# A change to a kernel

A Trainium2 kernel in raw Bass. Each change is traced through the code before it is run; then its result is given, and at the end why.

## The inputs

From the reference program:

~~~python
D_MODEL = 1024
BATCH = 1
SEQ = 512
DEPTH = 1
D_MIX = D_MODEL
N_DN_HEADS = 4
DN_HEAD_DIM = 128
D_DN = N_DN_HEADS * DN_HEAD_DIM
CONV_K = 4
CHUNK = 64
POOL_WINDOWS = (2, 4, 8, 16)
N_POOL_GROUPS = len(POOL_WINDOWS)
D_POOL = D_MIX - D_DN
POOL_GROUP_DIM = D_POOL // N_POOL_GROUPS
D_IN_PROJ = 4 * D_DN + 2 * N_DN_HEADS + D_POOL
SPLITS = (3 * D_DN, 4 * D_DN, 4 * D_DN + N_DN_HEADS, 4 * D_DN + 2 * N_DN_HEADS)
N_EXPERTS = 32
TOP_K = 4
D_EXPERT = D_MODEL
SWIGLU_LIMIT = 7.0
SWIGLU_ALPHA = 1.702
MOE_BLOCK = 256
RMS_EPS = 1e-6
L2_EPS = 1e-6
kernel_name = 'hybrid_deltanet_pool_moe_block'
_drawn_inputs = setup_inputs
def setup_inputs(seed: int = 0) -> dict:
    key = jax.random.key(seed)
    ks = jax.random.split(key, 18)
    L = DEPTH
    f32 = jnp.float32
    def nrm(k, shape, scale):
        return jax.random.normal(k, shape, f32) * scale
    x = nrm(ks[0], (BATCH, SEQ, D_MODEL), 1.0)
    attn_norm_w = 1.0 + nrm(ks[1], (L, D_MODEL), 0.02)
    w_in = nrm(ks[2], (L, D_MODEL, D_IN_PROJ), D_MODEL ** -0.5)
    conv_w = nrm(ks[3], (L, CONV_K, 3 * D_DN), CONV_K ** -0.5)
    a_log = jnp.log(jax.random.uniform(ks[4], (L, N_DN_HEADS), f32, 1.0, 16.0))
    dt = jnp.exp(jax.random.uniform(ks[5], (L, N_DN_HEADS), f32, math.log(1e-3), math.log(1e-1)))
    dt_bias = dt + jnp.log(-jnp.expm1(-dt))
    dn_norm_w = 1.0 + nrm(ks[6], (L, DN_HEAD_DIM), 0.02)
    pool_w = nrm(ks[7], (L, N_POOL_GROUPS, POOL_GROUP_DIM, POOL_GROUP_DIM), POOL_GROUP_DIM ** -0.5)
    pool_scale = 1.0 + nrm(ks[8], (L, D_POOL), 0.1)
    w_out = nrm(ks[9], (L, D_MIX, D_MODEL), D_MIX ** -0.5)
    ffn_norm_w = 1.0 + nrm(ks[10], (L, D_MODEL), 0.02)
    w_router = nrm(ks[11], (L, D_MODEL, N_EXPERTS), D_MODEL ** -0.5)
    b_router = nrm(ks[12], (L, N_EXPERTS), 0.01)
    w_gate_up = nrm(ks[13], (L, N_EXPERTS, D_MODEL, 2 * D_EXPERT), D_MODEL ** -0.5)
    b_gate_up = nrm(ks[14], (L, N_EXPERTS, 2 * D_EXPERT), 0.01)
    w_down = nrm(ks[15], (L, N_EXPERTS, D_EXPERT, D_MODEL), D_EXPERT ** -0.5)
    b_down = nrm(ks[16], (L, N_EXPERTS, D_MODEL), 0.01)
    final_norm_w = 1.0 + nrm(ks[17], (D_MODEL,), 0.02)
    return {'x': x, 'attn_norm_w': attn_norm_w, 'w_in': w_in, 'conv_w': conv_w,
            'a_log': a_log, 'dt_bias': dt_bias, 'dn_norm_w': dn_norm_w,
            'pool_w': pool_w, 'pool_scale': pool_scale, 'w_out': w_out,
            'ffn_norm_w': ffn_norm_w, 'w_router': w_router, 'b_router': b_router,
            'w_gate_up': w_gate_up, 'b_gate_up': b_gate_up, 'w_down': w_down,
            'b_down': b_down, 'final_norm_w': final_norm_w}
def setup_inputs(seed=0):
    import zlib
    import numpy as np
    out = dict(_drawn_inputs(seed))
    spreads = {}
    factors = {'b_gate_up': 8.0, 'b_down': 8.0, 'final_norm_w': 2.871}
    for name, (base, spread) in spreads.items():
        noise = np.random.default_rng([zlib.crc32(name.encode()), seed]).standard_normal(out[name].shape)
        drawn = base * np.exp(spread * noise) if base else spread * noise
        out[name] = __import__('jax').numpy.asarray(drawn.astype(out[name].dtype))
    for name, factor in factors.items():
        out[name] = (out[name] * factor).astype(out[name].dtype)
    return out
~~~

## The kernel

This version passes the check below. Parts that the changes do not touch are left out, as marked.

~~~python
import math
from contextlib import ExitStack
import concourse.bass as bass
from concourse import mybir
F32, I32, U32, BF16 = mybir.dt.float32, mybir.dt.int32, mybir.dt.uint32, mybir.dt.bfloat16
ALU, ACT, AX = mybir.AluOpType, mybir.ActivationFunctionType, mybir.AxisListType
P = 128
D = 1024
T = 512
TB = T // P
KD = D // P
H = 4
CONV = 4
CH = 64
NCH = T // CH
NC = 2 * NCH
WINDOWS = (2, 4, 8, 16)
PAD = max(WINDOWS)
NQKV = 3 * H
E, TOPK = 32, 4
SLOTS = 32
Q = P // SLOTS
# ... lines 23 to 28 left out
UNIT = 2 * D
# ... lines 30 to 34 left out
def moe_block(nc, x, attn_norm_w, w_in, conv_w, a_log, dt_bias, dn_norm_w, pool_w, pool_scale, w_out,
# ... lines 36 to 38 left out
    with ctx:
        def sb(name, shape, dt=F32):
            return ctx.enter_context(nc.sbuf_tensor(name, shape, dt))
        def sem(name):
            return ctx.enter_context(nc.semaphore(name))
        ring = sb("ring", [P, RING * UNIT])
        late = ring[:, EARLY * UNIT:]
        def room(at, *dims):
            n = 1
            for d in dims:
                n *= d
            flat = late[:, at:at + n]
            if len(dims) == 2:
                return flat.rearrange("p (a b) -> p a b", a=dims[0])
            if len(dims) == 3:
                return flat.rearrange("p (a b c) -> p a b c", a=dims[0], b=dims[1])
            return flat
# ... lines 56 to 61 left out
        h2 = room(8192, TB, D)
# ... lines 63 to 65 left out
        sqq = room(20480, H, T)
        VTOK = room(20480, NC, P)
        wout = room(14336, KD, D)
        pbuf = room(22528, 4, PAD + T)
        KTOK = room(24640, NC, P)
# ... lines 71 to 77 stand in the diff
        STs = ring[:, UNIT + 1024:UNIT + 1536].rearrange("p (a b d) -> p a b d", a=2, b=2)
        DIAG = ring[:, UNIT + 1536:2 * UNIT].rearrange("p (c f) -> p c f", c=4)
        X0, HOMES = 16, 18
        xs = ring[:, X0 * UNIT:HOMES * UNIT].rearrange("p (b d) -> p b d", b=TB)
        taken = [HOMES * UNIT]
        def early(*dims, dt=F32):
            n = math.prod(dims) // (2 if dt == BF16 else 1)
            v = ring[:, taken[0]:taken[0] + n]
            taken[0] += n
            assert taken[0] <= RING * UNIT
            v = v if dt == F32 else v.bitcast(dt)
            names = "abc"[:len(dims)]
            return v if len(dims) == 1 else v.rearrange(f"p ({' '.join(names)}) -> p {' '.join(names)}",
                                                        **dict(zip(names, dims)))
        hbuf = sb("hbuf", [P, KD * T])
        hT = hbuf[:, :].rearrange("p (k t) -> p k t", k=KD)
        cat = sb("cat", [P, KD * T])
        catT = cat[:, :].rearrange("p (k t) -> p k t", k=KD)
        xdiag = cat[:, 0:TB * P].rearrange("p (b i) -> p b i", b=TB)
# ... lines 97 to 103 stand in the diff
        cz, identC, negC = [aux[:, 1408 + CH * i:1472 + CH * i] for i in range(3)]
        below, above = [aux[:, 1600 + CH * i:1664 + CH * i] for i in range(2)]
        poolw = aux[:, 1792:].rearrange("p (g c) -> p g c", g=4)
        h2p = [v.bitcast(BF16).rearrange("p (b d) -> p b d", b=TB) for v in (
            hbuf[:, 0:TB * D // 2], hbuf[:, TB * D // 2:], aux[:, 0:TB * D // 2])]
        cst = early(8, P)
        ident, ones, same, lowS, causal, later, first, second = [cst[:, i, :] for i in range(8)]
        E3 = sb("E3", [96, SLOTS], BF16)
        iotas = room(27712, 3, CH).bitcast(I32)
# ... lines 113 to 121 stand in the diff
        gcs = early(4, NC)
        gex = early(4, NC)
        nk = early(3, NC)
        kcs = aux[:, 1728:1792].rearrange("p (n c) -> p n c", n=4)
        nq = early(NC)
        wrt = early(KD, E)
        wba = early(KD, SLOTS)
        S4 = early(SLOTS)
        so = early(3, NC)
        bch = sb("bch", [P, 2, 2])
        bcr = sb("bcr", [P, 2 * H + E])
        shared = early(2 * (PAD + T))
        pool_t = shared[:, :].rearrange("p (a b) -> p a b", a=2)
        fnw = shared[:, 0:D]
        bias3 = cat[0:96, 0:3 * D // 2].bitcast(BF16)
        icnt = early(PAD)
        lgs = early(TB, E)
        v8 = early(TB, 8)
        i8 = early(TB, 8, dt=U32)
        tk = early(4, TB, TOPK)
        oh, ohw = [room(26624 + 512 * i, TB * E, TOPK).rearrange("p (b e) k -> p b e k", b=TB) for i in range(2)]
        maskf, chn = room(27648, TB, E), room(28096, TB, E)
        nbi = early(E, dt=I32)
        nbf = early(4, E)
# ... lines 146 to 148 left out
        rank = sb("rank", [P, TB, E])
# ... lines 150 to 155 left out
        first_hot = aux[:, 2048:2304].bitcast(BF16).rearrange("p (b q s) -> p b q s", b=TB, q=Q)
        first_n = sb("first_n", [1, 1], I32)
        hot = cat[:, 1536:1792].bitcast(BF16).rearrange("p (b q s) -> p b q s", b=TB, q=Q)
# ... lines 159 to 170 left out
        ps = ctx.enter_context(nc.psum_tensor("ps", [P, 8, 512], F32))
        def bank(b, a=None):
            v = ps[:, b, :]
            return v.rearrange("p (a b) -> p a b", a=a) if a else v
# ... lines 175 to 178 left out
        def bc(v, n, at):
            return v.unsqueeze(at).to_broadcast([*v.shape[:at], n, *v.shape[at:]])
        x_in = [sem(f"x_in{i}") for i in range(TB)]
        par_in, wba_in, bc_in, pool_router_in, fnw_in, wout_in, braw_in = [sem(n) for n in (
            "par_in", "wba_in", "bc_in", "pool_router_in", "fnw_in", "wout_in", "braw_in")]
        win_in = [sem(f"win_in{i}") for i in range(3)]
        slot_in = [sem(f"slot_in{i}") for i in range(RING)]
        y_in = [sem(f"y_in{i}") for i in range(TB)]
        iota_ok, const_ok, lvl_ok, pool_step, pool_mix, bias_ok = [sem(n) for n in (
            "iota_ok", "const_ok", "lvl_ok", "pool_step", "pool_mix", "bias_ok")]
        std_ok, xdiag_ok, pcol_ps, pcol_ok, xt_ps, ht_ok, hraw_ok, rrow_ps = [sem(n) for n in (
            "std_ok", "xdiag_ok", "pcol_ps", "pcol_ok", "xt_ps", "ht_ok", "hraw_ok", "rrow_ps")]
        proj_ps, tap_ok, conv_ok, silu_ok, ba_ps, dve_step = [sem(n) for n in (
            "proj_ps", "tap_ok", "conv_ok", "silu_ok", "ba_ps", "dve_step")]
        gin_ok, gexp_in, gln_in, g_ok, gcum_ps, gcs_ok, gex_ok, spread_ok = [sem(n) for n in (
            "gin_ok", "gexp_in", "gln_in", "g_ok", "gcum_ps", "gcs_ok", "gex_ok", "spread_ok")]
        prep_ps, ktok_ps, vtok_ps = [sem(n) for n in (
            "prep_ps", "ktok_ps", "vtok_ps")]
        dx_ok, dexp_ok, nk_ok, rt_ok, rr_ok, ktok_ok, tr0_ok, tm_ok = [sem(n) for n in (
            "dx_ok", "dexp_ok", "nk_ok", "rt_ok", "rr_ok", "ktok_ok", "tr0_ok", "tm_ok")]
        qkt_ok, sqq_ok, nq_ok, vtok_ok, y_ps, ym_ok, tr_ps, tr_ok, trkv_ok = [sem(n) for n in (
            "qkt_ok", "sqq_ok", "nq_ok", "vtok_ok", "y_ps", "ym_ok", "tr_ps", "tr_ok", "trkv_ok")]
        u_ps, u_ok, w_ps, w_ok, kdn_ok, ws_ps, vn_ok, su_ps, st_ok, o_ps, o_ok = [sem(n) for n in (
            "u_ps", "u_ok", "w_ps", "w_ok", "kdn_ok", "ws_ps", "vn_ok", "su_ps", "st_ok", "o_ps", "o_ok")]
        intra_ok, osq_ok, oms_ok, ort_ok, diag_ok, dtr_ps, cat_ok = [sem(n) for n in (
# ... lines 204 to 211 stand in the diff
            "info_step", "slot_ok", "seld_ok", "sel_step", "hot_ok", "gat_ps", "idx_ps", "gu_half", "xgt_ok")]
        gub_used, w_used, gc_ok, uc_step, sg_ok, act_ok, actt_ok, dnb_used, ys_ok, scattered, rowi_ok = [sem(n) for n in (
            "gub_used", "w_used", "gc_ok", "uc_step", "sg_ok", "act_ok", "actt_ok", "dnb_used", "ys_ok",
# ... lines 215 to 222 stand in the diff
            def link(ins):
                n[0] += 1
                ins.then_inc(s, 1)
                eng.wait_ge(s, start + n[0])
# ... lines 227 to 239 left out
        y_pairs = pair_rows.rearrange("(t k q) c -> t (k q c)", k=TOPK, q=Q)
        n_conv = CONV - 1
        LEVELS = 5
        bias_rows = (x1_rows[0:96, :].rearrange("r c -> (r c)"), x1_rows[96:144, :].rearrange("r c -> (r c)"))
        x1_quarters = x1_rows.rearrange("t (q c) -> (t q) c", q=Q)
# ... lines 245 to 250 stand in the diff
            return ps[:, b:b + 2, :].rearrange("p a (c f) -> p (a c) f", f=f)
        def group(a):
            return slice(NC // 2 * a, NC // 2 * (a + 1))
        def colb(v, n):
            return bc(v, n, 2)
# ... lines 256 to 258 left out
        def _(sp):
            for b in range(TB):
                sp.dma_start(xs[:, b, :], x[0, b * P:(b + 1) * P, :]).then_inc(x_in[b], 16)
# ... lines 262 to 266 left out
            sp.dma_start(wba[:, :, :], w_in_v[:, :, C_BA:C_BA + SLOTS]).then_inc(wba_in, 16)
            load_piece(1)
            sp.dma_start(bcr[:, 0:H], dt_bias.to_broadcast([P, H])).then_inc(bc_in, 16)
            sp.dma_start(bcr[:, H:2 * H], a_log.to_broadcast([P, H])).then_inc(bc_in, 16)
            sp.dma_start(bcr[:, 2 * H:], b_router.to_broadcast([P, E])).then_inc(bc_in, 16)
# ... lines 272 to 274 left out
            sp.dma_start(poolw[:, :, :], pool_w[0].rearrange("g c d -> c g d")).then_inc(pool_router_in, 16)
            sp.dma_start(wrt[:, :, :], w_router[0].rearrange("(k p) e -> p k e", p=P)).then_inc(pool_router_in, 16)
# ... lines 277 to 282 left out
            for i in range(3):
                sp.dma_start(bias_rows[0].rearrange("(n p c) -> n p c", n=3, p=P)[i], bias_part[:, i, 0:256]).then_inc(bias_out, 16)
                sp.dma_start(bias_rows[1].rearrange("(n p c) -> n p c", n=3, p=P)[i], bias_part[:, i, 256:]).then_inc(bias_out, 16)
            sp.wait_ge(const_ok, 8)
            for n in range(4, 10):
                sp.wait_ge(proj_ps, 2 * (n - 2))
                load_piece(n)
                if n < 4 + TB:
                    sp.dma_start(y_pairs[(n - 4) * P:(n - 3) * P, :].rearrange("t (k c) -> t k c", k=TOPK),
                                 bc(zeros, TOPK, 1)).then_inc(zeroed, 16)
# ... lines 293 to 297 left out
            sp.dma_start(fnw, ffn_norm_w.to_broadcast([P, D])).then_inc(fnw_in, 16)
            load_unit(1, 1, 13)
            sp.wait_ge(ws_ps, NCH - 1)
            load_unit(0, 4, 4)
            sp.wait_ge(o_ps, NCH)
# ... lines 303 to 308 left out
            sp.wait_ge(op_ps, 2 * TB)
            sp.wait_ge(bias_out, 6 * 16)
            sp.dma_start(cat[0:96, 0:1024], bias_rows[0].rearrange("(r c) -> r c", r=96)).then_inc(bias_home, 16)
# ... lines 312 to 324 stand in the diff
            for n in range(X0, HOMES):
                load_unit(n // NU, n % NU, n)
            sp.wait_ge(tab_ok, 1)
            sp.wait_ge(gi_ok, 1)
# ... lines 329 to 350 left out
            sp.dma_start(fnw, final_norm_w.rearrange("(a n) -> a n", a=1).to_broadcast([P, D])).then_inc(fnw_in, 16)
            sp.wait_ge(scattered, blocks * 16)
            for b in range(TB):
                sp.dma_start(xs[:, b, :], x1_rows[b * P:(b + 1) * P, :]).then_inc(x_in[b], 16)
            for b in range(TB):
                sp.wait_ge(fin_o, b + 1)
                sp.dma_start(out[0, b * P:(b + 1) * P, :], xs[:, b, :]).then_inc(stored, 16)
            sp.wait_ge(stored, 16 * (TB + 1))
        @block.gpsimd
        def _(pool):
# ... lines 361 to 365 left out
            G.iota(iotaf[:, :], pattern=[[1, T + SLOTS]], base=0, channel_multiplier=0, **imprecise).then_inc(iota_ok, 1)
# ... lines 367 to 369 left out
            G.memset(epsc[:, 0:1], RMS_EPS).then_inc(const_ok, 1)
            G.memset(epsc[:, 1:2], L2_EPS).then_inc(const_ok, 1)
# ... lines 372 to 419 left out
            G.tensor_tensor(NG, mask(negC, NC), colb(gcs[:, 0], CH), ALU.subtract).then_inc(spread_ok, 1)
# ... lines 421 to 423 left out
            for g, w in enumerate(WINDOWS):
# ... lines 425 to 430 left out
                link(G.tensor_scalar(catT[:, H + g, :], src[:, PAD:], 1.0 / w, None, ALU.mult))
                link(G.tensor_tensor(catT[:, H + g, :], catT[:, H + g, :], pbuf[:, g, PAD:], ALU.subtract))
                link(G.tensor_tensor(src[:, PAD:PAD + w], src[:, PAD:PAD + w], icnt[:, 0:w], ALU.mult))
                G.tensor_tensor(catT[:, H + g, 0:w], src[:, PAD:PAD + w], pbuf[:, g, PAD:PAD + w],
# ... lines 435 to 452 stand in the diff
            pool.wait_ge(top_ok, 2)
            over_choices(bc(tk[:, 3], E, 2), gi[:, :, :, 0])
            for n in range(3):
# ... lines 456 to 459 left out
                else:
                    ins.then_inc(gi_ok, 1)
# ... lines 462 to 482 left out
        def _(act):
            A = nc.scalar.activation
# ... lines 485 to 487 left out
            def param(row, n, src):
                act.dma_start(prow[row:row + n, :], src).then_inc(par_in, 16)
            param(NANW, KD, attn_norm_w.rearrange("l (k p) -> (l k) p", p=P))
# ... lines 491 to 496 stand in the diff
                act.wait_ge(x_in[b], 16)
                link(A(junk, xs[:, b, :], ACT.Square, accum_out=sm[:, b:b + 1]))
                A(sm[:, 4 + b:5 + b], sm[:, b:b + 1], ACT.Sqrt, scale=1.0 / D, bias=epsc[:, 0:1]).then_inc(std_ok, 1)
            act.wait_ge(pcol_ok, 1)
            for k in range(2, KD):
                act.wait_ge(xt_ps, k + 1)
                A(hT[:, k, :], bank(k if k < KD - 1 else 2), ACT.Copy, scale=pcol[:, NANW + k:NANW + k + 1]).then_inc(hraw_ok, 1)
            def tap(m):
                n = tap_of(m)
                act.wait_ge(proj_ps, m + 1)
                A(cbuf[m % 2], bank(m % 2), ACT.Copy,
                  scale=pcol[:, NCV + n_conv * NQKV + n:NCV + n_conv * NQKV + n + 1]).then_inc(tap_ok, 1)
            def silu(m):
                act.wait_ge(conv_ok, m + 1)
                A(qkv[:, tap_of(m), :], cbuf[m % 2], ACT.Silu).then_inc(silu_ok, 1)
            def keep_pool(g):
                act.wait_ge(proj_ps, NQKV + g + 1)
                A(pbuf[:, g, PAD:], bank((NQKV + g) % 2), ACT.Copy).then_inc(silu_ok, 1)
            def silu_z(h):
                act.wait_ge(proj_ps, NQKV + H + h + 1)
                A(zs[:, h, :], bank((NQKV + H + h) % 2), ACT.Silu).then_inc(silu_ok, 1)
            def keep_k_tokens(a):
                act.wait_ge(ktok_ps, a + 1)
                for i in range(2):
                    c = NC // 2 * a + 4 * i
                    A(KTOK[:, c:c + 4], bank(6 + i, 4), ACT.Copy).then_inc(ktok_ok, 1)
            def keep_v_tokens(a):
                act.wait_ge(vtok_ps, a + 1)
                for i in range(2):
                    c = NC // 2 * a + 4 * i
                    A(VTOK[:, c:c + 4], bank(6 + i, 4), ACT.Copy).then_inc(vtok_ok, 1)
            def keep_inverse(s, a):
                act.wait_ge(tr_ps, 2 * s + a + 1)
                A(TR[:, group(a)], bank(3 + 2 * a, 8), ACT.Copy, scale=-1.0).then_inc(tr_ok, 1)
            def keep_u(a):
                act.wait_ge(u_ps, a + 1)
                for i in range(2):
                    c = NC // 2 * a + 4 * i
                    A(UU[:, c:c + 4], bank((2, 6)[a] + i, 4), ACT.Copy).then_inc(u_ok, 1)
            def keep_w(a):
                act.wait_ge(w_ps, a + 1)
                for hh in range(2):
                    A(WT[:, group(a), hh, :], bank(4 + hh, 8), ACT.Copy).then_inc(w_ok, 1)
# ... lines 540 to 588 left out
            act.wait_ge(silu_ok, 2 * H)
            for h in range(H):
                A(sqq[:, h], qs[:, h], ACT.Square).then_inc(sqq_ok, 1)
# ... lines 592 to 640 left out
            root_o(2)
            keep_intra(7)
# ... lines 643 to 664 stand in the diff
                for half in range(2):
                    act.wait_ge(gc_ok, 2 * g + (half + 1))
                    A(sg[:, half], gc[:, half], ACT.Sigmoid, scale=ALPHA).then_inc(sg_ok, 1)
# ... lines 668 to 671 left out
                A(ys, ps[:, 1, 0:QD], ACT.Copy, scale=wslot[:, 0:1]).then_inc(ys_ok, 1)
# ... lines 673 to 678 left out
            for b in range(TB):
                act.wait_ge(fin_sum, b + 1)
                A(pairs_in[:, b, D:2 * D], xs[:, b, :], ACT.Square, accum_out=sm[:, 28 + b:29 + b]).then_inc(fin_sq, 1)
                act.wait_ge(fin_sq, b + 1)
                A(sm[:, 32 + b:33 + b], sm[:, 28 + b:29 + b], ACT.Sqrt, scale=1.0 / D, bias=epsc[:, 0:1]).then_inc(fin_rt, 1)
        @block.vector
        def _(dve):
            V = nc.vector
            link = chain(dve, dve_step)
            def step(ins, s, count):
                ins.then_inc(s, 1)
                dve.wait_ge(s, count)
# ... lines 691 to 709 left out
            def rstd_diagonal(b):
                dve.wait_ge(const_ok, 3)
                dve.wait_ge(std_ok, b + 1)
                link(V.reciprocal(sm[:, 8 + b:9 + b], sm[:, 4 + b:5 + b]))
                V.tensor_scalar(xdiag[:, b, :], ident, sm[:, 8 + b:9 + b], None, ALU.mult).then_inc(xdiag_ok, 1)
# ... lines 715 to 721 stand in the diff
                link(V.tensor_scalar(hT[:, k, :], bank(k), pcol[:, NANW + k:NANW + k + 1], None, ALU.mult))
            rstd_diagonal(3)
            dve.wait_ge(rrow_ps, 1)
            for k in range(KD):
# ... lines 726 to 734 left out
            def conv(m):
                t, n = cbuf[m % 2], tap_of(m)
                dve.wait_ge(tap_ok, m + 1)
                for j in range(1, CONV):
                    at = NCV + (n_conv - j) * NQKV + n
                    ins = V.scalar_tensor_tensor(out=t[:, j:], in0=bank(m % 2)[:, 0:T - j], scalar=pcol[:, at:at + 1],
# ... lines 741 to 751 left out
            dve.wait_ge(part_ps, 1)
            V.tensor_copy(ba_part, bank(6)).then_inc(part_ok, 1)
# ... lines 754 to 785 left out
            for hh in range(2):
                r = slice(CH * hh, CH * (hh + 1))
                ins = V.tensor_tensor(gcs[r, 1], gcs[r, 1], gcs[r, 0], ALU.subtract)
# ... lines 789 to 832 left out
                V.tensor_tensor(TRk[:, group(a)], bank(3 + 2 * a, 8), colb(kcs[:, 2, group(a)], CH), ALU.mult).then_inc(trkv_ok, 1)
            def keys_decayed(a):
# ... lines 835 to 840 stand in the diff
                V.tensor_tensor(QKT[:, group(a)], bank(6 + a, 8), DX[:, group(a)], ALU.mult).then_inc(qkt_ok, 1)
            level(0, 0)
# ... lines 843 to 867 left out
            def values(n):
                dve.wait_ge(ws_ps, n)
                dve.wait_ge(u_ok, 2 if n < 4 else 4)
                V.tensor_tensor(UU[:, 2 * n:2 * n + 2], UU[:, 2 * n:2 * n + 2], bank(6, 4)[:, 0:2], ALU.subtract).then_inc(vn_ok, 1)
# ... lines 872 to 884 left out
            def output(n):
                dve.wait_ge(intra_ok, n)
                for a in range(2):
                    c = 2 * n + a
                    ins = V.scalar_tensor_tensor(out=UU[:, c, :], in0=bank(7, 4)[:, a], scalar=gex[:, 0, c:c + 1],
# ... lines 890 to 895 left out
            def diagonal(b):
# ... lines 897 to 900 left out
                V.tensor_tensor(DIAG, mask(ident, 4), colb(so[:, 1, 4 * b:4 * b + 4], P), ALU.mult).then_inc(diag_ok, 1)
            def merged(b):
                dve.wait_ge(dtr_ps, b + 1)
                dve.wait_ge(silu_ok, NQKV + 2 * H)
# ... lines 905 to 937 left out
            mean_o(3)
            diagonal(2)
# ... lines 940 to 962 stand in the diff
            def slots_of(g):
                dve.wait_ge(idx_ps, g + 1)
                if not isinstance(g, int):
                    dve.wait_ge(ys_ok, g)
                step(V.tensor_reduce(wslot[:, :], ps[:, 7, 0:6].rearrange("p (n c) -> p c n", n=3), AX.X, ALU.add),
# ... lines 968 to 973 left out
            def swiglu_half(g, half):
# ... lines 975 to 980 left out
                V.tensor_scalar(gc[:, half], ps[:, b, 0:P], LIMIT, None, ALU.min).then_inc(gc_ok, 1)
# ... lines 982 to 984 left out
                step(V.scalar_tensor_tensor(out=uc[:, half], in0=uc[:, half], scalar=1.0, in1=gc[:, half], op0=ALU.add,
                                            op1=ALU.mult), uc_step, n * 2 + 2)
# ... lines 987 to 1017 stand in the diff
            link(V.tensor_copy(nbf[:, 0, :], nbi[:, :]))
            link(V.tensor_scalar(nbf[:, 0, :], nbf[:, 0, :], 1.0, None, ALU.max))
            link(V.tensor_scalar(nbf[:, 0, 0:1], nbf[:, 0, 0:1], 2.0, None, ALU.max))
            V.tensor_copy(first_n[0:1, 0:1], nbf[0:1, 0, 0:1]).then_inc(first_ok, 1)
            link(V.scalar_tensor_tensor(out=key[:, 0, :], in0=nbf[:, 0, :], scalar=float(E), in1=iotaf[:, 0:E],
# ... lines 1023 to 1040 left out
            dve.wait_ge(gi_ok, 1)
# ... lines 1042 to 1071 left out
            def make_hot(g, count):
                e = dve.value_load(tab[0:1, bass.ds(g + (E + 1), 1)], min_val=0, max_val=E - 1)
                s0 = dve.value_load(tab[0:1, bass.ds(g + (E + 1 + P), 1)], min_val=0, max_val=T)
                V.tensor_copy(selu[:, :], E3[:, bass.ds(e, 1)].to_broadcast([96, SLOTS])).then_inc(sel_step, 1)
                V.tensor_copy(gie[:, :, :], gip[:, :, bass.ds(e, 1), :].rearrange("p b a c -> p b (a c)")).then_inc(sel_step, 1)
                slots = bc(bc(iotaf[:, bass.ds(s0, SLOTS)], Q, 1), TB, 1)
                mine = bc(bc(rank[:, :, bass.ds(e, 1)].rearrange("p b a -> p (b a)"), Q, 2), SLOTS, 3)
                dve.wait_ge(sel_step, count * 2 - 2)
# ... lines 1080 to 1099 left out
            dve.wait_ge(fnw_in, 32)
# ... lines 1101 to 1106 left out
        def _(pe):
            mm, tr = nc.tensor.matmul, nc.tensor.transpose
# ... lines 1109 to 1111 left out
            for b in range(TB):
                pe.wait_ge(x_in[b], 16)
                for k in range(KD - 1):
                    last = x_transposed(b, k, k)
# ... lines 1116 to 1123 stand in the diff
                pe.wait_ge(xdiag_ok, b + 1)
                last = mm(bank(7)[:, b * P:(b + 1) * P], ones, xdiag[:, b, :], start=True, stop=True)
# ... lines 1126 to 1146 left out
            def project_out(n, lo=0, hi=KD):
                b, half = n // 2, n % 2
                if lo == 0:
                    if n == 0:
                        pe.wait_ge(wout_in, 16)
                        pe.wait_ge(pooled_ok, 4)
                    if n < 2:
                        pe.wait_ge(silu_ok, NQKV + 2 * H - 1 + n)
                    else:
                        pe.wait_ge(x1_ok, n - 1)
                if lo <= 4 < hi:
                    pe.wait_ge(cat_ok, b + 1)
                for i in range(lo, hi):
                    k = (i + H) % KD
                    last = mm(bank(n % 2), catT[:, k, b * P:(b + 1) * P], wout[:, k, 512 * half:512 * (half + 1)],
                              start=i == 0, stop=i == KD - 1)
                if hi == KD:
                    last.then_inc(op_ps, 1)
            def four_chunks(out, w, src, s):
# ... lines 1166 to 1175 stand in the diff
            def chunk_of(v, n, h):
                return v[:, h, CH * n:CH * (n + 1)]
            def products(b0, left, s):
                for n in range(NCH):
# ... lines 1180 to 1206 left out
            def u_rows(a):
                pe.wait_ge(trkv_ok, 2 * a + 2)
                pe.wait_ge(vtok_ok, 2 * a + 2)
                for c in range(NC // 2):
                    for hh in range(2):
                        at = NC // 2 * a + c
# ... lines 1213 to 1215 left out
            def w_rows(a):
# ... lines 1217 to 1220 left out
                for c in range(NC // 2):
                    for hh in range(2):
                        at = NC // 2 * a + c
# ... lines 1224 to 1238 left out
            def state_change(n):
# ... lines 1240 to 1242 left out
                else:
                    pe.wait_ge(vn_ok, n)
                    pe.wait_ge(st_ok, n)
# ... lines 1246 to 1266 left out
            def pool_mixed(g):
                pe.wait_ge(pool_mix, g + 1)
                if g == 0:
                    pe.wait_ge(pool_router_in, 2 * 16)
                    pe.wait_ge(w_ok, 4)
                else:
                    pe.wait_ge(pooled_ok, g)
                mm(bank(5), poolw[:, g, :], catT[:, H + g, :], start=True, stop=True).then_inc(pool_ps, 1)
            def heads_transposed(b):
# ... lines 1276 to 1278 left out
                elif b == 1:
                    pe.wait_ge(pooled_ok, 4)
                else:
                    pe.wait_ge(cat_ok, b - 1)
                heads_of = bank(4 + b % 2).rearrange("p (a b n i) -> p a n b i", a=2, b=2, n=2)
                for i in range(4):
# ... lines 1285 to 1300 stand in the diff
            project(1)
            pe.wait_ge(const_ok, 7)
            pe.wait_ge(part_ok, 1)
            for n in range(NCH):
# ... lines 1305 to 1319 left out
            pe.wait_ge(silu_ok, H)
# ... lines 1321 to 1350 left out
            pe.wait_ge(sqq_ok, H)
# ... lines 1352 to 1411 left out
            project_out(0, 4, 6)
            outputs(7)
            project_out(0, 6)
            project_out(1, 0, 4)
# ... lines 1416 to 1438 stand in the diff
                    last = mm(ps[:, 4, i * E:(i + 1) * E], pml[0:E, i, :], key[0:E, 1, :], start=True, stop=True)
                last.then_inc(tab_ps, 1)
            def tables_turned():
                pe.wait_ge(ebc_ok, 2)
# ... lines 1443 to 1454 stand in the diff
                                      hot[:, b, 0, :], rows, start=b == 0 and n == 0, stop=b == TB - 1 and n == 2)
                last.then_inc(gat_ps, 1)
            def numbers(free, hot=hot, gie=gie):
                if free is not None:
                    pe.wait_ge(slot_ok, free)
# ... lines 1460 to 1467 left out
            def gate_up_bias(g):
                bias = bias3[:, 0:2 * D].rearrange("p (s c) -> p s c", s=2)
# ... lines 1470 to 1506 left out
            def expert_block(g, e):
                gate_up_bias(g)
                gate_up(e, 0)
                gate_up(e, 1)
# ... lines 1511 to 1518 stand in the diff
            gate_up(0, 0)
            gate_up(0, 1)
            counts_spread()
            gather(2, 1)
            pe.wait_ge(gi_ok, 1)
# ... lines 1524 to 1527 left out
            pe.wait_ge(first_ok, 1)
# ... lines 1529 to 1555 left out
~~~

## The check

Each version is built for the chip and then run in the instruction-level simulator with its race detector on. The run must end, and the outputs must be finite and agree with the reference within bounds. A version can fail by a data race, a semaphore race, a deadlock, NaN or inf, wrong values, a read of memory that it has not written, or a refusal by the build. The simulator fills memory that was never written with NaN and refuses most reads of bytes that still belong to an earlier tile.

## Change 1, to the kernel above

~~~diff
--- before.py
+++ after.py
@@ -71,7 +71,7 @@
         cbuf = [room(26688 + 512 * i, T) for i in range(2)]
         ba_part = room(27904, T)
         osq = room(27904, P)
-        h2T = room(24576, KD, T)
+        x1T = [room(24576 + 1024 * i, KD, P) for i in range(2)]
         braw = ring[:, UNIT:UNIT + 768]
         bias_part = ring[:, UNIT + 768:UNIT + 1920].rearrange("p (n c) -> p n c", n=3)
         QKT = ring[:, UNIT:UNIT + 1024].rearrange("p (c f) -> p c f", c=NC)
@@ -97,7 +97,8 @@
         DX = cat[:, 0:1024].rearrange("p (c f) -> p c f", c=NC)
         TRk = DX
         TR = cat[:, 1024:2048].rearrange("p (c f) -> p c f", c=NC)
-        lg_part = cat[:, 1536:2048]
+        lg_part = [room(28224 + P * i, P) for i in range(2)]
+        sq_junk = room(27136, D // 2)
         aux = sb("aux", [P, 2304])
         ST = aux[:, 0:1024].rearrange("p (n a b d) -> p n a b d", n=2, a=2, b=2)
         lvl = aux[:, 1024:1408].rearrange("p (s f) -> p s f", s=6)
@@ -113,9 +114,9 @@
         iotaf = sb("iotaf", [P, T + SLOTS])
         cstb = early(2, P, dt=BF16)
         maskb = early(TB, E, dt=BF16)
-        prow = early(P)[0:61]
-        pcol = sb("pcol", [P, 61])
-        NANW, NCV, NDN, NPS = 0, 8, 56, 57
+        NANW, NCV, NDN, NPS, NFN, NPAR = 0, 8, 56, 57, 61, 69
+        prow = early(P)[0:NPAR]
+        pcol = sb("pcol", [P, NPAR])
         sm = sb("sm", [P, 48])
         epsc = sb("epsc", [P, 2])
         gt = early(12, NC)
@@ -204,8 +205,8 @@
             "intra_ok", "osq_ok", "oms_ok", "ort_ok", "diag_ok", "dtr_ps", "cat_ok")]
         GROW, KK, BROW, QK, NQ = range(1, 6)
         GUM_OK, NG_OK, BI_OK = range(1, 4)
-        pool_ps, pooled_ok, op_ps, x1_ok, s2_ok, h2_ok, h2t_ps, h2t_lo, lg_ps = [sem(n) for n in (
-            "pool_ps", "pooled_ok", "op_ps", "x1_ok", "s2_ok", "h2_ok", "h2t_ps", "h2t_lo", "lg_ps")]
+        pool_ps, pooled_ok, op_ps, x1_ok, s2_ok, h2_ok, x1t_ps, x1t_ok, lg_ps = [sem(n) for n in (
+            "pool_ps", "pooled_ok", "op_ps", "x1_ok", "s2_ok", "h2_ok", "x1t_ps", "x1t_ok", "lg_ps")]
         top_ok, texp_ok, mask_ok, rank_ps, ebc_ok, tab_ps, tab_ok = [sem(n) for n in (
             "top_ok", "texp_ok", "mask_ok", "rank_ps", "ebc_ok", "tab_ps", "tab_ok")]
         info_step, slot_ok, seld_ok, sel_step, hot_ok, gat_ps, idx_ps, gu_half, xgt_ok = [sem(n) for n in (
@@ -215,8 +216,8 @@
             "scattered", "rowi_ok")]
         fin_sum, fin_sq, fin_rt, fin_o, stored, act_step = [sem(n) for n in (
             "fin_sum", "fin_sq", "fin_rt", "fin_o", "stored", "act_step")]
-        h2t_hi, bias_out, bias_home, gi_ok, less_ok, h2p_ok, first_ok = [sem(n) for n in (
-            "h2t_hi", "bias_out", "bias_home", "gi_ok", "less_ok", "h2p_ok", "first_ok")]
+        bias_out, bias_home, gi_ok, less_ok, h2p_ok, first_ok = [sem(n) for n in (
+            "bias_out", "bias_home", "gi_ok", "less_ok", "h2p_ok", "first_ok")]
         part_ps, part_ok, zeroed = [sem(n) for n in ("part_ps", "part_ok", "zeroed")]
         def chain(eng, s, start=0):
             n = [0]
@@ -245,6 +246,7 @@
         zeros = cat[:, 2048:2048 + D]
         pairs_in = ring[:, 4 * UNIT:12 * UNIT].rearrange("p (b c) -> p b c", b=TB)
         assert all(not 4 <= slot_of(E - 1, u)[0] < 12 for u in range(NU))
+        halves = [slice(0, D // 2), slice(D // 2, D)]
         def tap_of(m):
             return m + H if m < H else (m - H if m < 2 * H else m)
         def pair_bank(b, f):
@@ -312,13 +314,13 @@
             sp.dma_start(cat[0:96, 1024:1536], bias_rows[1].rearrange("(r c) -> r c", r=96)).then_inc(bias_home, 16)
             for n in (9, 10, 11, 12):
                 load_unit(n // NU, n % NU, n)
-            sp.wait_ge(h2_ok, TB)
+            sp.wait_ge(x1_ok, 2 * TB)
             sp.wait_ge(bias_home, 2 * 16)
             sp.dma_start(x1_rows.rearrange("(b p) d -> p b d", p=P), xs).then_inc(stored, 16)
-            sp.wait_ge(part_ps, 2)
+            sp.wait_ge(part_ps, 1 + TB)
             for n in (14,):
                 load_unit(n // NU, n % NU, n)
-            sp.wait_ge(h2p_ok, 3 * TB)
+            sp.wait_ge(h2p_ok, 6 * TB)
             for n in (6, 7):
                 load_unit(n // NU, n % NU, n)
             sp.wait_ge(stored, 16)
@@ -435,18 +437,17 @@
                                 ALU.subtract).then_inc(pool_mix, 1)
                 pool.wait_ge(pool_mix, g + 1)
             for b in range(TB):
-                pool.wait_ge(h2t_ps, 2 * b + 2)
-                pool.wait_ge(h2p_ok, b + 1)
-                G.tensor_tensor(h2[:, b, :], h2[:, b, :], h2p[0][:, b, :], ALU.subtract).then_inc(less_ok, 1)
-            for b in range(TB):
-                pool.wait_ge(h2p_ok, TB + b + 1)
-                G.tensor_tensor(h2[:, b, :], h2[:, b, :], h2p[1][:, b, :], ALU.subtract).then_inc(less_ok, 1)
+                for n in range(2):
+                    for half in range(2):
+                        pool.wait_ge(h2p_ok, 6 * b + 2 * n + half + 1)
+                        v = h2[:, b, halves[half]]
+                        G.tensor_tensor(v, v, h2p[n][:, b, halves[half]], ALU.subtract).then_inc(less_ok, 1)
             def over_choices(weights, out):
                 link(G.tensor_tensor(ohw[:, :, :, :], oh[:, :, :, :], weights, ALU.mult))
                 for a in range(2):
                     link(G.tensor_tensor(ohw[:, :, :, a], ohw[:, :, :, a], ohw[:, :, :, a + 2], ALU.add))
                 link(G.tensor_tensor(out, ohw[:, :, :, 0], ohw[:, :, :, 1], ALU.add))
-            pool.wait_ge(mask_ok, 1)
+            pool.wait_ge(mask_ok, TB)
             over_choices(bc(bc(iotaf[:, 0:TOPK], E, 1), TB, 1), chn)
             link(G.tensor_tensor(gi[:, :, :, 1], maskb[:, :, :], bc(rowbase[:, :], E, 2), ALU.mult))
             link(G.tensor_tensor(gi[:, :, :, 1], gi[:, :, :, 1], chn, ALU.add))
@@ -491,6 +492,7 @@
             param(NCV, CONV * NQKV, conv_w[0].rearrange("j (k p) -> (j k) p", p=P))
             param(NDN, 1, dn_norm_w)
             param(NPS, 4, pool_scale.rearrange("l (k p) -> (l k) p", p=P))
+            param(NFN, KD, ffn_norm_w.rearrange("l (k p) -> (l k) p", p=P))
             act.wait_ge(const_ok, 2)
             link(A(sm[:, 8:9], epsc[:, 0:1], ACT.Sqrt))
             for b in range(TB):
@@ -643,22 +645,19 @@
             squares_o(7)
             root_o(3)
             for b in range(TB):
+                act.wait_ge(x1_ok, 2 * b + 1)
+                link(A(sq_junk, xs[:, b, halves[0]], ACT.Square, accum_out=sm[:, 20 + b:21 + b]))
+                link(A(sm[:, 36 + b:37 + b], sm[:, 20 + b:21 + b], ACT.Identity, scale=1.0 / D, bias=epsc[:, 0:1]))
                 act.wait_ge(x1_ok, 2 * b + 2)
-                if b == 0:
-                    act.wait_ge(st_ok, NCH - 1)
-                link(A(ps[:, 2:4, :].rearrange("p a b -> p (a b)"), xs[:, b, :], ACT.Square, accum_out=sm[:, 20 + b:21 + b]))
-                A(sm[:, 24 + b:25 + b], sm[:, 20 + b:21 + b], ACT.Sqrt, scale=1.0 / D, bias=epsc[:, 0:1]).then_inc(s2_ok, 1)
-            for b in range(TB):
-                act.wait_ge(h2_ok, b + 1)
-                A(h2p[0][:, b, :], h2[:, b, :], ACT.Copy).then_inc(h2p_ok, 1)
-                act.wait_ge(h2t_ps, 2 * b + 2)
-                A(h2T[:, 4:8, b * P:(b + 1) * P], bank(5 + 2 * (b % 2), 4), ACT.Copy).then_inc(h2t_hi, 1)
-            for b in range(TB):
-                act.wait_ge(less_ok, b + 1)
-                A(h2p[1][:, b, :], h2[:, b, :], ACT.Copy).then_inc(h2p_ok, 1)
-            for b in range(TB):
-                act.wait_ge(less_ok, TB + b + 1)
-                A(h2p[2][:, b, :], h2[:, b, :], ACT.Copy).then_inc(h2p_ok, 1)
+                link(A(sq_junk, xs[:, b, halves[1]], ACT.Square, accum_out=sm[:, 28 + b:29 + b]))
+                A(sm[:, 24 + b:25 + b], sm[:, 28 + b:29 + b], ACT.Sqrt, scale=1.0 / D, bias=sm[:, 36 + b:37 + b]).then_inc(s2_ok, 1)
+                for half in range(2):
+                    act.wait_ge(h2_ok, 2 * b + half + 1)
+                    A(h2p[0][:, b, halves[half]], h2[:, b, halves[half]], ACT.Copy).then_inc(h2p_ok, 1)
+                for n in range(2):
+                    for half in range(2):
+                        act.wait_ge(less_ok, 4 * b + 2 * n + half + 1)
+                        A(h2p[n + 1][:, b, halves[half]], h2[:, b, halves[half]], ACT.Copy).then_inc(h2p_ok, 1)
             act.wait_ge(top_ok, 1)
             A(tk[:, 1], tk[:, 2], ACT.Exp).then_inc(texp_ok, 1)
             def activate(g):
@@ -715,7 +714,7 @@
             rstd_diagonal(0)
             rstd_diagonal(1)
             dve.wait_ge(pcol_ps, 1)
-            step(V.tensor_copy(pcol[:, :], ps[:, 7, 0:61]), pcol_ok, 1)
+            step(V.tensor_copy(pcol[:, :], ps[:, 7, 0:NPAR]), pcol_ok, 1)
             rstd_diagonal(2)
             for k in range(2):
                 dve.wait_ge(xt_ps, k + 1)
@@ -835,6 +834,8 @@
                 dve.wait_ge(w_ps, a + 1)
                 V.tensor_tensor(KTOK[:, group(a)], KTOK[:, group(a)], colb(kcs[:, 3, group(a)], P), ALU.mult).then_inc(kdn_ok, 1)
             conv(9)
+            dve.wait_ge(pool_router_in, 2 * 16)
+            link(V.tensor_tensor(wrt[:, :, :], wrt[:, :, :], bc(pcol[:, NFN:NFN + KD], E, 2), ALU.mult))
             dve.wait_ge(bias_out, 6 * 16)
             dve.wait_ge(prep_ps, QK)
             for a in range(2):
@@ -940,23 +941,66 @@
             merged(2)
             diagonal(3)
             merged(3)
-            dve.wait_ge(fnw_in, 16)
-            for b in range(TB):
-                for half in range(2):
-                    n = 2 * b + half
-                    dve.wait_ge(op_ps, n + 1)
-                    v = xs[:, b, 512 * half:512 * (half + 1)]
-                    V.tensor_tensor(v, v, bank(n % 2), ALU.add).then_inc(x1_ok, 1)
+            def residual(b, half):
+                n = 2 * b + half
+                dve.wait_ge(op_ps, n + 1)
+                v = xs[:, b, halves[half]]
+                V.tensor_tensor(v, v, bank(n % 2), ALU.add).then_inc(x1_ok, 1)
+            def x1_turned(b, half):
+                dve.wait_ge(x1t_ps, 2 * b + half + 1)
+                if b >= 2:
+                    dve.wait_ge(part_ps, b)
+                V.tensor_copy(x1T[b % 2][:, 4 * half:4 * half + 4, :], bank(4 + 2 * (b % 2) + half, 4)).then_inc(x1t_ok, 1)
+            def normed(b):
                 dve.wait_ge(x1_ok, 2 * b + 2)
                 dve.wait_ge(s2_ok, b + 1)
                 link(V.reciprocal(sm[:, 40 + b:41 + b], sm[:, 24 + b:25 + b]))
-                V.scalar_tensor_tensor(out=h2[:, b, :], in0=xs[:, b, :], scalar=sm[:, 40 + b:41 + b], in1=fnw,
-                                       op0=ALU.mult, op1=ALU.mult).then_inc(h2_ok, 1)
-            for n in range(0, 2 * TB, 2):
-                dve.wait_ge(h2t_ps, n + 1)
-                V.tensor_copy(h2T[:, 0:4, (n // 2) * P:(n // 2 + 1) * P], bank(4 + 2 * (n // 2 % 2), 4)).then_inc(h2t_lo, 1)
-            dve.wait_ge(part_ps, 2)
-            V.tensor_copy(lg_part, bank(4)).then_inc(part_ok, 1)
+                for half in range(2):
+                    V.scalar_tensor_tensor(out=h2[:, b, halves[half]], in0=xs[:, b, halves[half]], scalar=sm[:, 40 + b:41 + b],
+                                           in1=fnw[:, halves[half]], op0=ALU.mult, op1=ALU.mult).then_inc(h2_ok, 1)
+            def logit_chunks(b):
+                dve.wait_ge(part_ps, b + 2)
+                if b >= 2:
+                    dve.wait_ge(lg_ps, b - 1)
+                V.tensor_copy(lg_part[b % 2], ps[:, 3, 0:P]).then_inc(part_ok, 1)
+            def chosen(b):
+                dve.wait_ge(lg_ps, b + 1)
+                link(V.scalar_tensor_tensor(out=lgs[:, b, :], in0=ps[:, 2, b * E:(b + 1) * E], scalar=sm[:, 40 + b:41 + b],
+                                            in1=bcr[:, 2 * H:], op0=ALU.mult, op1=ALU.add))
+                link(V.max(out=v8[:, b, :], in_=lgs[:, b, :]))
+                link(V.max_index(i8[:, b, :], v8[:, b, :], lgs[:, b, :]))
+                link(V.tensor_copy(tk[:, 0, b], i8[:, b, 0:TOPK]))
+                link(V.tensor_tensor(oh[:, b], bc(iotaf[:, 0:E], TOPK, 2), bc(tk[:, 0, b], E, 1), ALU.is_equal))
+                link(V.tensor_reduce(maskf[:, b], oh[:, b], AX.X, ALU.add))
+                step(V.tensor_copy(maskb[:, b], maskf[:, b]), mask_ok, b + 1)
+            dve.wait_ge(fnw_in, 16)
+            residual(0, 0)
+            residual(0, 1)
+            residual(1, 0)
+            x1_turned(0, 0)
+            x1_turned(0, 1)
+            residual(1, 1)
+            normed(0)
+            logit_chunks(0)
+            residual(2, 0)
+            x1_turned(1, 0)
+            x1_turned(1, 1)
+            chosen(0)
+            normed(1)
+            residual(2, 1)
+            logit_chunks(1)
+            residual(3, 0)
+            x1_turned(2, 0)
+            x1_turned(2, 1)
+            chosen(1)
+            normed(2)
+            logit_chunks(2)
+            x1_turned(3, 0)
+            chosen(2)
+            residual(3, 1)
+            x1_turned(3, 1)
+            normed(3)
+            logit_chunks(3)
             def rows_T(count):
                 dve.wait_ge(gat_ps, count)
                 V.transpose(xgT, ps[:, 2, 0:QD]).then_inc(xgt_ok, 1)
@@ -987,31 +1031,27 @@
                 dve.wait_ge(sg_ok, n + 1)
                 step(V.tensor_tensor(act_[:, half], uc[:, half], sg[:, half], ALU.mult), act_ok, n + 1)
                 V.transpose(actT[:, half], act_[:, half]).then_inc(actt_ok, 1)
-            dve.wait_ge(lg_ps, 1)
-            link(V.tensor_tensor(lgs[:, :, :], ps[:, 0, 0:TB * E].rearrange("p (b e) -> p b e", b=TB),
-                                 bc(bcr[:, 2 * H:], TB, 1), ALU.add))
-            for b in range(TB):
-                link(V.max(out=v8[:, b, :], in_=lgs[:, b, :]))
-                link(V.max_index(i8[:, b, :], v8[:, b, :], lgs[:, b, :]))
-            link(V.tensor_copy(tk[:, 0], i8[:, :, 0:TOPK]))
-            link(V.tensor_tensor(oh[:, :, :, :], bc(bc(iotaf[:, 0:E], TB, 1), TOPK, 3), bc(tk[:, 0], E, 2), ALU.is_equal))
-            link(V.tensor_reduce(maskf, oh[:, :, :, :], AX.X, ALU.add))
-            step(V.tensor_copy(maskb[:, :, :], maskf), mask_ok, 1)
-            step(V.tensor_tensor(tk[:, 2], v8[:, :, 0:TOPK], bc(v8[:, :, 0], TOPK, 2), ALU.subtract), top_ok, 1)
-            dve.wait_ge(rank_ps, 1)
-            rk = ps[:, 1, 0:TB * E].rearrange("p (b e) -> p b e", b=TB)
-            link(V.tensor_scalar(rank[:, :, :], rk, 1.0, None, ALU.add))
-            link(V.tensor_tensor(rank[:, :, :], rank[:, :, :], maskb[:, :, :], ALU.mult))
-            link(V.tensor_scalar(rank[:, :, :], rank[:, :, :], -1.0, None, ALU.add))
             slots_at = lambda s0: bc(bc(iotaf[:, s0:s0 + SLOTS], Q, 1), TB, 1)
             mine_first = bc(bc(rank[:, :, 0:1].rearrange("p b a -> p (b a)"), Q, 2), SLOTS, 3)
-            step(V.tensor_tensor(first_hot, slots_at(0), mine_first, ALU.is_equal), hot_ok, 1)
+            def ranked(b0, b1, at):
+                dve.wait_ge(rank_ps, b1)
+                mine, masked = rank[:, b0:b1, :], maskb[:, b0:b1, :]
+                rk = ps[:, at, b0 * E:b1 * E].rearrange("p (b e) -> p b e", e=E)
+                link(V.tensor_scalar(mine, rk, 1.0, None, ALU.add))
+                link(V.tensor_tensor(mine, mine, masked, ALU.mult))
+                link(V.tensor_scalar(mine, mine, -1.0, None, ALU.add))
+                return V.tensor_tensor(first_hot[:, b0:b1], slots_at(0)[:, b0:b1], mine_first[:, b0:b1], ALU.is_equal)
+            link(ranked(0, TB - 1, 0))
             step(V.tensor_copy(selu[:, :], E3[:, 0:1].to_broadcast([96, SLOTS])), sel_step, 1)
             step(V.tensor_copy(seld[:, :], selu[:, :]), seld_ok, 1)
+            chosen(TB - 1)
+            step(V.tensor_tensor(tk[:, 2], v8[:, :, 0:TOPK], bc(v8[:, :, 0], TOPK, 2), ALU.subtract), top_ok, 1)
+            step(ranked(TB - 1, TB, 1), hot_ok, 1)
             dve.wait_ge(texp_ok, 1)
             link(V.tensor_reduce(nbf[:, 0, 0:TB], tk[:, 1], AX.X, ALU.add))
             link(V.reciprocal(nbf[:, 0, 8:8 + TB], nbf[:, 0, 0:TB]))
             step(V.tensor_tensor(tk[:, 3], tk[:, 1], bc(nbf[:, 0, 8:8 + TB], TOPK, 2), ALU.mult), top_ok, 2)
+            dve.wait_ge(rank_ps, TB + 1)
             link(V.tensor_scalar(nbf[:, 0, :], ps[:, 1, TB * E:(TB + 1) * E], float(SLOTS - 1), None, ALU.add))
             link(V.tensor_copy(nbi[:, :], nbf[:, 0, :]))
             link(V.tensor_scalar(nbi[:, :], nbi[:, :], SLOTS.bit_length() - 1, None, ALU.arith_shift_right))
@@ -1116,8 +1156,8 @@
                     if b == TB - 1:
                         last.then_inc(xt_ps, 1)
                 if b == 1:
-                    pe.wait_ge(par_in, 16 * 4)
-                    tr(ps[:, 7, 0:61], prow[:, :], ident[0:61, 0:61]).then_inc(pcol_ps, 1)
+                    pe.wait_ge(par_in, 16 * 5)
+                    tr(ps[:, 7, 0:NPAR], prow[:, :], ident[0:NPAR, 0:NPAR]).then_inc(pcol_ps, 1)
             pe.wait_ge(const_ok, 6)
             pe.wait_ge(pcol_ok, 1)
             for b in range(TB):
@@ -1166,10 +1206,6 @@
                 for k in range(KD):
                     q = k % Q
                     last = mm(out[SLOTS * q:SLOTS * (q + 1), :], w[:, k, :], src[:, k, :], start=k < Q, stop=k >= Q)
-                last.then_inc(s, 1)
-            def sum_chunks(out, part, n, s):
-                for b in range(TB):
-                    last = mm(out[:, b * n:(b + 1) * n], part[:, b * P:(b + 1) * P], S4[:, 0:n], start=True, stop=True)
                 last.then_inc(s, 1)
             def rows(hh):
                 return slice(CH * hh, CH * (hh + 1))
@@ -1285,16 +1321,28 @@
                     last = mm(heads_of[:, i % 2, i // 2], UU[:, 4 * b + i, :], DIAG[:, i, :].rearrange("p (b i) -> p b i", b=2),
                               start=True, stop=True)
                 last.then_inc(dtr_ps, 1)
-            def h2_transposed(b):
-                pe.wait_ge(h2_ok, b + 1)
+            def x1_transposed(b, half):
+                pe.wait_ge(x1_ok, 2 * b + half + 1)
                 pe.wait_ge(cat_ok, TB)
-                for half in range(2):
-                    if b >= 2:
-                        pe.wait_ge((h2t_lo, h2t_hi)[half], b - 1)
-                    for i in range(4):
-                        k = 4 * half + i
-                        last = tr(bank(4 + 2 * (b % 2) + half, 4)[:, i, :], h2[:, b, k * P:(k + 1) * P], ident)
-                    last.then_inc(h2t_ps, 1)
+                if b >= 2:
+                    pe.wait_ge(x1t_ok, 2 * (b - 2) + half + 1)
+                for i in range(4):
+                    k = 4 * half + i
+                    last = tr(bank(4 + 2 * (b % 2) + half, 4)[:, i, :], xs[:, b, k * P:(k + 1) * P], ident)
+                last.then_inc(x1t_ps, 1)
+            def logits_part(b):
+                pe.wait_ge(x1t_ok, 2 * b + 2)
+                pe.wait_ge(part_ok, b + 1)
+                four_chunks(ps[:, 3, 0:P], wrt, x1T[b % 2], part_ps)
+            def logits_sum(b):
+                pe.wait_ge(part_ok, b + 2)
+                mm(ps[:, 2, b * E:(b + 1) * E], lg_part[b % 2], S4[:, 0:E], start=True, stop=True).then_inc(lg_ps, 1)
+            def ranks(b, at):
+                pe.wait_ge(mask_ok, min(b + 1, TB))
+                for a in range(min(b + 1, TB)):
+                    last = mm(ps[:, at, b * E:(b + 1) * E], cstb[:, 0 if a == b else 1, :], maskb[:, a, :], start=a == 0,
+                              stop=a == min(b, TB - 1))
+                last.then_inc(rank_ps, 1)
             project(0)
             pe.wait_ge(wba_in, 16)
             four_chunks(bank(6), wba, hT, part_ps)
@@ -1416,23 +1464,36 @@
             heads_transposed(2)
             project_out(1, 4)
             heads_transposed(3)
-            for n in range(2, 2 * TB):
-                project_out(n)
-                if n % 2:
-                    h2_transposed(n // 2 - 1)
-            h2_transposed(TB - 1)
-            pe.wait_ge(h2t_lo, TB)
-            pe.wait_ge(h2t_hi, TB)
-            pe.wait_ge(pool_router_in, 2 * 16)
-            four_chunks(bank(4), wrt, h2T, part_ps)
-            pe.wait_ge(part_ok, 2)
-            sum_chunks(bank(0), lg_part, E, lg_ps)
-            pe.wait_ge(mask_ok, 1)
-            for b in range(TB + 1):
-                for a in range(min(b + 1, TB)):
-                    last = mm(ps[:, 1, b * E:(b + 1) * E], cstb[:, 0 if a == b else 1, :], maskb[:, a, :], start=a == 0,
-                              stop=a == min(b, TB - 1))
-            last.then_inc(rank_ps, 1)
+            project_out(2)
+            x1_transposed(0, 0)
+            x1_transposed(0, 1)
+            project_out(3)
+            logits_part(0)
+            project_out(4)
+            logits_sum(0)
+            x1_transposed(1, 0)
+            x1_transposed(1, 1)
+            project_out(5)
+            logits_part(1)
+            project_out(6)
+            logits_sum(1)
+            x1_transposed(2, 0)
+            x1_transposed(2, 1)
+            project_out(7, 0, 4)
+            logits_part(2)
+            x1_transposed(3, 0)
+            project_out(7, 4, 6)
+            logits_sum(2)
+            project_out(7, 6)
+            x1_transposed(3, 1)
+            logits_part(3)
+            pe.wait_ge(x1_ok, 2 * TB - 1)
+            for b in range(TB - 1):
+                ranks(b, 0)
+            logits_sum(TB - 1)
+            pe.wait_ge(x1_ok, 2 * TB)
+            for b in (TB - 1, TB):
+                ranks(b, 1)
             def counts_spread():
                 pe.wait_ge(ebc_ok, 1)
                 for i in range(2):
@@ -1443,12 +1504,14 @@
                 for i in range(2):
                     last = mm(ps[0:1, 5, i * P:(i + 1) * P], ebc[:, i:i + 1], ident, start=True, stop=True)
                 last.then_inc(tab_ps, 1)
-            def gather(count, free, hot=hot):
+            def gather(count, free, hot=hot, landing=False):
                 pe.wait_ge(hot_ok, count)
                 if free is not None:
                     pe.wait_ge(xgt_ok, free)
                 for b in range(TB):
                     for n in range(3):
+                        if landing:
+                            pe.wait_ge(h2p_ok, 6 * b + 2 * n + 2)
                         for q in range(Q):
                             rows = h2p[n][:, b, :].rearrange("p (j r) -> p j r", r=P)[:, :, SLOTS * q:SLOTS * (q + 1)]
                             last = mm(ps[SLOTS * q:SLOTS * (q + 1), 2, 0:QD].rearrange("p (j i) -> p j i", i=SLOTS),
@@ -1511,8 +1574,7 @@
                 gather(g + 2, g + 1)
                 numbers(g + 1)
                 down(g, e)
-            pe.wait_ge(h2p_ok, 3 * TB)
-            gather(1, None, first_hot)
+            gather(1, None, first_hot, landing=True)
             pe.wait_ge(bias_home, 2 * 16)
             pe.wait_ge(sel_step, 1)
             gate_up_bias(0)
~~~

### Trace

1. The diff, in order.
- Rooms: `h2T` gives way to `x1T[0..1]` at 24576 and 25600. `lg_part` moves from `cat` to rooms 28224 and 28352. `sq_junk` is new at 27136..27648.
- `prow`/`pcol` grow from 61 to 69 entries, with a fifth `par_in` load and a transpose of 69 rows in bank 7.
- Semaphores: `h2t_*` go; `x1t_ps` and `x1t_ok` arrive.
- SP: new thresholds `x1_ok` 8, `part_ps` 5, `h2p_ok` 24.
- Pool: subtractions per block and half; `mask_ok` threshold 4.
- ACT: squares in halves (`sm` 20, 28, 36, 24), then three half copies per block.
- DVE: `wrt` is scaled by `pcol[NFN..]`; residual, turn, norm, logits and choice run per block; ranks are taken in two parts.
- PE: transposes of `xs` in banks 4..7, `logits_part` in bank 3, `logits_sum` in bank 2, ranks 0..2 in bank 0 and ranks 3, 4 in bank 1, and `gather(..., landing=True)`.

2. Parameters. Rows 61..68 are loaded by `param(NFN, KD, ...)`. There are five loads and PE waits `par_in` 80. The transpose writes `ps[:, 7, 0:69]`; the first row product in bank 7 waits `pcol_ok`. Column NFN+k holds `ffn_norm_w[k*128+p]`, which matches `wrt[p, k, e]`. DVE waits `pool_router_in` 32 before scaling and links the write. PE reads `wrt` in `logits_part(0)` after `x1t_ok` 2, later on DVE. The logits become rstd·(x1·(w·norm)) + bias, the same value as before.

3. Rooms. `x1T` spans 24576..26624, `oh` 26624..27136, `sq_junk` 27136..27648 (the bytes of `ohw`), `maskf` 27648..27776, `chn` 28096..28224, `lg_part` 28224..28480.
Does Pool write `ohw` while ACT still writes `sq_junk`? Pool waits `mask_ok` 4, set by `chosen(3)`, which follows `normed(3)` and its `s2_ok` 4, after the last square. Closed.
`x1T` overlaps KTOK and the tail of `pbuf`. Its first write waits `x1t_ps` 1, issued on PE after the state matmuls and after `pooled_ok` 4 in `project_out(0)`. Closed on the printed lines; some room definitions are left out.

4. PE against DVE over the loop. PE order: project 2, turn 00, 01, project 3, part 0, project 4, sum 0, turn 10, 11, project 5, part 1, project 6, sum 1, turn 20, 21.
- First: DVE does residuals 1, 2, 3 (`op_ps` 3 from project 2), copies at `x1t_ps` 1 and 2, and the residual at `op_ps` 4. PE part 0 needs `x1t_ok` 2 and `part_ok` 1. `logit_chunks(0)` needs `part_ps` 2, since `wba` gave the first count.
- Middle: project 6 needs `x1_ok` 5 from residual(2,0), already done. Turn 20 needs `x1_ok` 5 and `x1t_ok` 1. The copy into `x1T[0]` needs `part_ps` 2, the end of part 0.
- Last: turn 30 needs `x1_ok` 7 from residual(3,0). Sum 2 needs `part_ok` 4 from `logit_chunks(2)`. Residual(3,1) needs `op_ps` 8. Turn 31 needs `x1_ok` 8, part 3 needs `x1t_ok` 8, and `logit_chunks(3)` needs `part_ps` 5.
No cycle. The DVE then waits `rank_ps` 3, which needs masks 1..3 only, and `chosen(3)` waits `lg_ps` 4, which PE gives after those ranks. No deadlock.

5. Do banks 2 and 3 meet two engines at once? `logits_part(b)` waits `part_ok` b+1, the evacuation of the previous chunk. `logits_sum(1)` waits `part_ok` 3, incremented by `logit_chunks(1)` after `chosen(0)` has read bank 2. The same order holds for sum 2 (after `chosen(1)`) and sum 3 (after `chosen(2)`). `gather` writes bank 2 after `hot_ok` 1, past `chosen(3)`. Closed. In banks 4..7 each half block has its own bank, freed by `x1t_ok`.

6. ACT, DVE and Pool. `h2p_ok` runs 6b+1 and 6b+2 for part 0, 6b+3 and 6b+4 for part 1, 6b+5 and 6b+6 for part 2. Pool waits 6b+2n+half+1 and gives `less_ok` 4b+2n+half+1, exactly what ACT waits for. For b=3, n=1, half=1 Pool waits 22, `less_ok` reaches 16, and the last copy gives 24. `gather` waits 6b+2n+2, ending at 24. The square root is of ss2/D + (ss1/D + eps), with each statistic linked before use. PE no longer reads `h2`, so the dropped Pool wait on `h2t_ps` is not missed.

7. SP. Slot 14, going by the matching offsets, is the `x1T` room; `part_ps` 5 ends both the reads of `x1T` and the transposes of `xs`. `h2p_ok` 24 ends the uses of `h2`. The store waits `x1_ok` 8, and `stored` 16 precedes the reload of the `xs` slots. Closed.

8. Ranks, first part. `pe.wait_ge(x1_ok, 2 * TB - 1)` frees bank 0 of project 6. Ranks 0, 1 and 2 write bank 0 and give `rank_ps` 1, 2, 3. DVE waits `rank_ps` 3, and nothing more goes to bank 0 until PE passes later waits; the next PE rank writes are in bank 1. Closed.

9. Ranks, second part. PE runs `for b in (TB - 1, TB): ranks(b, 1)`. `ranks(3, 1)` waits `mask_ok` 4, issues four matmuls into `ps[:, 1, 96:128]` and gives `rank_ps` 4. `ranks(4, 1)` waits `mask_ok` min(5, 4) = 4, already met, so with no further wait it issues four matmuls into `ps[:, 1, 128:160]` and gives `rank_ps` 5.
The DVE, after `chosen(3)`, does the `top_ok` subtraction and then `ranked(TB - 1, TB, 1)`, whose wait is `dve.wait_ge(rank_ps, b1)` with b1 = 4. It then reads `ps[:, 1, 96:128]`.
What orders that read against the matmuls of `ranks(4, 1)`? Not `rank_ps` 4, which fires before them. `dve.wait_ge(rank_ps, TB + 1)` stands only later, before the counts are read. PE waits on nothing that the DVE gives after the read. So a VectorE read and TensorE writes on bank 1, all quadrants, are unordered.
The columns differ, but the Trainium skill's PSUM page says that disjoint columns of one bank and quadrant still collide, and that the guard must be by bank × quadrant. In the old code one `rank_ps` count followed all five groups, so the read came after every write.

10. Can it overlap in time? After `mask_ok` 4 the DVE has only one [128, 16] subtraction before the wait, while PE has eight short matmuls. The read becomes ready at the fourth, with four more queued behind it. The windows lie close together, so an overlap is likely.

11. Remaining places. `first_hot` at `aux` 2048..2304 is disjoint from `h2p[2]` at 0..2048. The shapes in `chosen` agree at [128, 32, 4]. Neither closes nor adds anything.

12. Weighing. The counts, rooms, values and progress all hold on the printed lines. The one fault is step 9: a bank 1 read by the DVE gated at `rank_ps` 4 while PE still writes that bank for `rank_ps` 5. The forecast is a data race of the PSUM bank kind; the doubt is whether the detector judges this pair by bank, since the bytes are disjoint.

Verdict before the run: it fails with a data race (chance of passing: 27 in 100).

### Result

The version failed with a data race.

~~~text
PsumBankConflict: PSUM bank conflict (core 0): DVE READ(ps) and the earlier PE WRITE(ps) both use PSUM bank 1, partitions 0-31, and nothing orders them: the earlier instruction is PE instruction #1055 and engine DVE is only synchronized with PE instructions through #1051.
Prior Instruction I-7165 :  PE Matmult out=[dt.float32@ps_set+640:[[4096, 128], [1, 32]]] in=[dt.bfloat16@ring_set+76128:[[81920, 128], [1, 32]], dt.bfloat16@ring_set+75904:[[81920, 128], [1, 128]]] start_tensor_calc=False stop_tensor_calc=True tile_size=(128, 128) tile_position=(0, 0)  update:S[rank_ps]++1
Current Instruction I-5553 : DVE TensorScalarPtr wait:S[rank_ps]>=4 out=[dt.float32@rank_set+96:[[128, 128], [1, 32]]] in=[dt.float32@ps_set+608:[[4096, 128], [1, 32]], 1] op0=AluOpType.add reverse0=False op1=AluOpType.bypass reverse1=False apply_transpose=False is_tensor_scalar_addr=False is_scalar_tensor_tensor=False is_tensor_tensor_scan=False negate_second_output=False  update:S[dve_step]++1
~~~

## Trying a fix

Step 9 found it: I-5553 reads `ps` at 608 in bank 1 on `rank_ps` 4, while PE #1055, I-7165 of `ranks(4, 1)`, writes 640 in that bank. The read needs count 5; moving the existing `TB + 1` wait ahead supplies it and keeps the split.

~~~diff
--- before.py
+++ after.py
@@ -1047,4 +1047,5 @@
             chosen(TB - 1)
             step(V.tensor_tensor(tk[:, 2], v8[:, :, 0:TOPK], bc(v8[:, :, 0], TOPK, 2), ALU.subtract), top_ok, 1)
+            dve.wait_ge(rank_ps, TB + 1)
             step(ranked(TB - 1, TB, 1), hot_ok, 1)
             dve.wait_ge(texp_ok, 1)
@@ -1052,5 +1053,4 @@
             link(V.reciprocal(nbf[:, 0, 8:8 + TB], nbf[:, 0, 0:TB]))
             step(V.tensor_tensor(tk[:, 3], tk[:, 1], bc(nbf[:, 0, 8:8 + TB], TOPK, 2), ALU.mult), top_ok, 2)
-            dve.wait_ge(rank_ps, TB + 1)
             link(V.tensor_scalar(nbf[:, 0, :], ps[:, 1, TB * E:(TB + 1) * E], float(SLOTS - 1), None, ALU.add))
             link(V.tensor_copy(nbi[:, :], nbf[:, 0, :]))
~~~

Count 5 comes with the last matmul into bank 1, so both DVE reads follow every write of both rank groups. `ranks(4, 1)` needs only `mask_ok` 4, which `chosen(3)` gives before the moved wait, so no cycle arises. The wait inside `ranked` stays and is harmless. Banks 0, 2 and 3 are guarded by printed waits. The remaining doubt is a later fault in left-out lines that the stopped run did not reach. Chance of passing: 87 in 100.

The patched version passed the check.

The passing run confirms the forecast: with `rank_ps` 5 awaited first, no bank report and no later fault appears; the patched version was not run on a chip. The patch cures the fault and keeps both rank groups in bank 1. It gives up the overlap of the group 3 read with the matmuls of `ranks(4, 1)`. With the `TB + 1` wait left where change 1 had it, holding those on PE until `hot_ok` 1 would order the pair too, untested; together with the moved wait it would deadlock, since `hot_ok` 1 comes only after `rank_ps` 5 there.

## Why change 1 failed

The bytes are disjoint, but the rule that decides, in the message and on the Trainium skill's PSUM page, goes by bank and quadrant. Before the change one `rank_ps` increment followed all five groups, so every DVE read came after every write.

A run on a chip could go wrong too: the page measured PSUM_COLLISION (status 1004) for such overlaps, disjoint columns included, and says that colliding readers mostly get wrong data, with fewer wrong elements for smaller footprints. Whether the two overlap on a given run was not tested.

The trace in hindsight. The forecast was right, and step 9 decided it. One count in step 1 is wrong: it gives ACT "three half copies per block", but the code makes six (three parts in two halves), as step 6 counts; the verdict does not rest on it. Step 12's doubt, "whether the detector judges this pair by bank", is settled: it does. Step 10's "an overlap is likely" is an estimate no run timed. Step 7 infers slot 14 "going by the matching offsets", and step 3 notes that some room definitions are left out. The patched version passed, so no second fault showed behind the first.

To carry over. When one completion count over several PSUM groups is split into a count per group, check each early read against the later groups' matmuls by bank and quadrant, not by columns. Where they share a bank, order the later group's matmuls before or after the read, for instance by giving the reader the last group's count, or give the later group another bank.
